# A change to a kernel

A Trainium2 kernel in Tile. Each change is traced through the code before it is run; then its result is given, and at the end why.

## The inputs

From the reference program:

~~~python
D_MODEL = 1024
BATCH = 1
SEQ = 256
DEPTH = 2
CONV_WIDTH = D_MODEL // 2
CONV_HEADS = 8
CONV_K = 3
POOL_WIDTH = D_MODEL // 2
POOL_WINDOWS = (2, 4, 8, 16)
POOL_GROUPS = len(POOL_WINDOWS)
POOL_GROUP_DIM = POOL_WIDTH // POOL_GROUPS
MIX_WIDTH = CONV_WIDTH + POOL_WIDTH
IN_COLS = 4 * CONV_WIDTH + 2 * POOL_WIDTH
NORM_EPS = 1e-6
N_MIXERS = 4
HEAD_DIM = 64
Q_BLOCK = 128
D_FF = 2816
EPS = 1e-6
NEG = -1e30
FORCE = 1e9
NSA_HQ = 16
NSA_HKV = 4
CMP_BLOCK = 32
CMP_STRIDE = 16
CMP_HIDDEN = 256
SEL_BLOCK = 64
SEL_TOPK = 16
NSA_WINDOW = 512
NSA_IN = NSA_HQ * HEAD_DIM + 6 * NSA_HKV * HEAD_DIM + 3 * NSA_HQ
DIFF_H = 8
DIFF_IN = 3 * DIFF_H * 2 * HEAD_DIM
GDN_H = 8
GDN_DK = 128
GDN_DV = 128
GDN_CONV = 4
GDN_CHUNK = 64
GDN_QKV = GDN_H * (2 * GDN_DK + GDN_DV)
GDN_IN = GDN_QKV + 2 * GDN_H + GDN_H * GDN_DV
SWA_HQ = 16
SWA_HKV = 4
SWA_WINDOW = 128
SWA_IN = (SWA_HQ + 2 * SWA_HKV) * HEAD_DIM
f32 = jnp.float32
_drawn_inputs = setup_inputs
def setup_inputs(seed=0):
    out = dict(first_inputs(seed))
    for name, value in second_inputs(seed + 1).items():
        if name != "x":
            out[name + "_2"] = value
    return out
def setup_inputs(seed=0):
    import zlib
    import numpy as np
    out = dict(_drawn_inputs(seed))
    spreads = {}
    factors = {'g_post': 2.785,
     'ffn1_norm_2': 5.364,
     'mix_norm_2': 3.338,
     'ffn2_norm_2': 6.351,
     'nsa_q_norm_2': 8.0,
     'nsa_k_norm_2': 8.0,
     'nsa_cmp_pos_2': 8.0,
     'diff_q_norm_2': 5.885,
     'diff_k_norm_2': 7.162,
     'diff_subln_2': 7.621}
    for name, (base, spread) in spreads.items():
        noise = np.random.default_rng([zlib.crc32(name.encode()), seed]).standard_normal(out[name].shape)
        drawn = base * np.exp(spread * noise) if base else spread * noise
        out[name] = __import__('jax').numpy.asarray(drawn.astype(out[name].dtype))
    for name, factor in factors.items():
        out[name] = (out[name] * factor).astype(out[name].dtype)
    return out
~~~

## The kernel

This version passes the check below. Parts that the changes do not touch are left out, as marked.

~~~python
import math
from contextlib import ExitStack
import numpy as np
import concourse.bass as bass
import concourse.tile as tile
from concourse import mybir
from concourse._compat import with_exitstack
F32 = mybir.dt.float32
F32R = mybir.dt.float32r
I32 = mybir.dt.int32
AF = mybir.ActivationFunctionType
ALU = mybir.AluOpType
AX = mybir.AxisListType
T = 256
# ... lines 15 to 17 left out
NFF = DFF // 128
# ... lines 19 to 24 left out
NSLOPE = [2.0 ** (-8.0 * i / 16) for i in range(1, 17)]
DSLOPE = [2.0 ** (-8.0 * i / 8) for i in range(1, 9)]
LAM_INIT = 0.8 - 0.6 * math.exp(-0.3)
RING_RAW, RING_HI, RING_LO = 4, 3, 3
CW = 2048
NKM = 6
GAP_WIN = 2
KMAN = 0
DTAIL = ((0, 2), (1, 2), (2, 2), (3, 2), (0, 3), (1, 3), (2, 3), (3, 3))
DPREP = (7, 11, 13)
DORD = (("dqk", 0), ("dv", 0), ("dqk", 1), ("dqk", 2), ("dqk", 3), ("dv", 1))
DNORM = ((0, 1, 3, 5, 6),
         (0, 0, 2, 5, 6),
         (0, 0, 1, 4, 5),
         (0, 0, 1, 6, 6))
DSEQ = ("S0", "M0", "S1", "X0", "M1", "G0", "X1", "T0", "G1", "T1", "V0", "V1", "N1", "N2", "N3", "O")
DAT = ((15, 16, 16, 18, 18, 18, 18, 18, 18, 19, 19, 20, 22, 22, 26, 26),
       (30, 30, 31, 31, 32, 32, 32, 32, 32, 34, 34, 34, 35, 37, 38, 39),
# ... lines 43 to 48 stand in the diff
          ("gap", 0): [(1, 4, 1), (1, 5, 1), (1, 6, 1), (1, 7, 1)]}
ADA_PE = [(l, j) for v in ADA_AT.values() for l, j, pe in v if pe]
URG = 300
RS_A, RS_B, RS_C = 0.3755206278511626, -3.334403276049452, 4.9973733441164345
class Layout:
    def __init__(self):
        self.cols = {}
        self.n = 0
    def add(self, name, n):
        self.cols[name] = (self.n, n)
        self.n += n
CL = Layout()
for _n, _w in (("ident", 128), ("ones", 128), ("nbias", 384),
               ("cbias", 30), ("valid", 2), ("invalid", 2), ("corr", 64), ("nsl", 32), ("nsl4", 32), ("invs", 16), ("invd", 32)):
    CL.add(_n, _w)
PL = Layout()
for _n, _w in (("g_pre", 16), ("b_ada", 48), ("g_post", 16), ("ccol", 8), ("w_conv", 24), ("pool_scale", 8),
               ("ffn1", 16), ("mix", 16), ("ffn2", 16), ("kn0", 1), ("kn12", 2), ("qn", 1), ("dqn", 1), ("dkn", 1), ("subln", 1), ("pos", 32),
# ... lines 67 to 69 left out
def weave(prep, post):
    hi, lo = prep
    n, m = len(lo), len(post)
    out = list(hi)
    i = j = 0
    while i < n or j < m:
        if j < m and (i >= n or j * n <= i * m):
            out.append(post[j])
            j += 1
        else:
            out.append(lo[i])
            i += 1
    return out
class Stream:
    def __init__(self, nc, pool):
        self.nc, self.pool = nc, pool
        self.src, self.raw, self.hl, self.done = [], [], [], []
# ... lines 87 to 89 left out
    def add(self, ap, cols, split=True):
        self.src.append((ap, cols, split))
        self.raw.append(None)
        self.hl.append(None)
        self.done.append(False)
# ... lines 95 to 99 left out
            t = self.pool.tile([128, CW], F32, tag="raw", name=f"raw{i}", bufs=RING_RAW)
# ... lines 101 to 108 left out
    def ahead(self, i, n):
        while n and i + 1 < len(self.src):
            i += 1
            n -= self.src[i][2]
        return i
    def prep(self, upto):
        nc = self.nc
        hi, lo = [], []
        while self.npd <= min(upto, len(self.src) - 1):
# ... lines 118 to 122 left out
            def alloc(i=i):
                h = self.pool.tile([128, CW], F32R, tag="hi", name=f"hi{i}", bufs=RING_HI)
                l = self.pool.tile([128, CW], F32R, tag="lo", name=f"lo{i}", bufs=RING_LO)
                self.hl[i] = (h, l)
            npiece = 2 if cols >= 512 else 1
            w = cols // npiece
            for p in range(npiece):
                def fh(i=i, p=p, w=w, alloc=alloc):
                    if p == 0:
                        alloc()
                    sl = slice(p * w, (p + 1) * w)
                    nc.scalar.copy(self.hl[i][0][:, sl], self.raw[i][:, sl])
                def fl(i=i, p=p, w=w, last=(p == npiece - 1)):
                    h, l = self.hl[i]
                    sl = slice(p * w, (p + 1) * w)
                    nc.vector.tensor_tensor(l[:, sl], self.raw[i][:, sl], h[:, sl].bitcast(F32), op=ALU.subtract)
                    if last:
                        self.finish(i)
                hi.append(fh)
                lo.append(fl)
        return hi, lo
PHASES = ("first", 0, "nsa", 1, 2, "diff", 3)
@with_exitstack
def body(ctx: ExitStack, tc, d, out, phases=PHASES):
    nc = tc.nc
    V, A, PE = nc.vector, nc.scalar, nc.tensor
    sb = ctx.enter_context(tc.tile_pool(name="sb", bufs=1))
    ps = ctx.enter_context(tc.tile_pool(name="ps", bufs=1, space=bass.MemoryType.PSUM))
    st = Stream(nc, sb)
    def mm(o, lhsT, rhs, start, stop):
        PE.matmul(o, lhsT, rhs, start=start, stop=stop, skip_group_check=True)
    def mm3(o, wh, wl, ah, al, start, stop):
        mm(o, wh, ah, start, False)
        mm(o, wh, al, False, False)
        mm(o, wl, ah, False, stop)
    def t512(name, dt=F32):
        return sb.tile([128, 512], dt, tag="t512", name=name, bufs=8)
    def t256(name):
        return sb.tile([128, 256], F32, tag="t256", name=name, bufs=4)
    def tiny(name, n):
        return sb.tile([128, 64], F32, tag="tiny", name=name, bufs=12)[:, :n]
    def pmm(name):
        return ps.tile([128, 512], F32, tag="mm", name=name, bufs=4)
    def p_s(name):
        return ps.tile([128, 512], F32, tag="s", name=name, bufs=2)
    def p_pt(name):
        return ps.tile([128, 512], F32, tag="pt", name=name, bufs=1)
    def p_o(name):
        return ps.tile([128, 512], F32, tag="o", name=name, bufs=1)
    cst = sb.tile([128, CL.n], F32, name="cst")
    par = sb.tile([128, PL.n], F32, name="par")
    x = sb.tile([128, KD, T], F32, name="x")
    xhl = sb.tile([128, KD, 2, T], F32R, name="xhl")
    xh, xl = xhl[:, :, 0, :], xhl[:, :, 1, :]
    S2 = sb.tile([128, 512], F32, name="S2")
    rB = sb.tile([128, T], F32, name="rB")
    def C(name):
        o, n = CL.cols[name]
        return cst[:, o:o + n]
    def P(name):
        o, n = PL.cols[name]
        return par[:, o:o + n]
    regA = sb.tile([128, NFF * T], F32, tag="regA", name="regA0")
# ... lines 186 to 189 left out
    regB = sb.tile([128, NFF * T], F32R, tag="regB", name="regB0")
# ... lines 191 to 198 left out
    sid = {}
    def add(key, ap, cols, split=True):
        sid[key] = st.add(ap, cols, split)
    def add_first():
# ... lines 203 to 205 left out
        for nm, lo, hi in (("win", NKM, 12), ("wout", 0, 4), ("gap", 0, 1)):
            for j in range(lo, hi):
                if nm != "gap":
                    add((nm, 0, j), d[nm][0, j], 2048)
# ... lines 210 to 212 left out
                for l, i, pe in ADA_AT.get((nm, j), ()):
# ... lines 214 to 220 left out
    def add_ffn(n):
        for j in range(NFF):
            add(("fin", n, j), d["fin"][n, j], 2048)
        for j in range(4):
            for q, (k0, k1) in enumerate(FK):
                add(("fout", n, j, q), d["fout"][n, j, :, k0 * 256:k1 * 256], (k1 - k0) * 256)
    FK = ((0, 8), (8, 15), (15, 22))
    def add_nsa():
        for nm in ("kc", "vc"):
            add((nm,), d["n_" + nm], 2048)
        for nm in ("nk", "gt", "w1", "nq0", "w1b", "nv", "nq1"):
            if nm[:2] == "w1":
                o = 2 * (nm == "w1b")
                for i in range(o, o + 2):
                    add(("w1", i), d["n_w1"][i], 2048, False)
            elif nm == "gt":
                add(("gt",), d["n_gt"], 8 * 128)
            else:
                for i in range(2):
                    add((nm, i), d[nm][i], 2048)
# ... lines 241 to 244 left out
        for nm, g in DORD:
# ... lines 246 to 258 left out
    state = {"pend": [], "done": False}
    LA = 2
    def run(quanta, pre=(), bg=()):
        for f in pre:
            f()
        n, m, e = len(quanta), len(bg), 0
        for i, q in enumerate(quanta):
            q()
            while e < (i + 1) * m // n:
                bg[e]()
                e += 1
        while e < m:
            bg[e]()
            e += 1
# ... lines 273 to 277 left out
    def in_order(on):
        if on:
            state["man"] = tc.manual_schedule(engines=MAN)
            state["man"].__enter__()
        elif state.get("man"):
            state.pop("man").__exit__(None, None, None)
    def step(key, quanta, post, pre=(), extra_bg=(), keep=False):
        i = sid[key] if key is not None else None
        preps = st.prep(st.ahead(i, LA)) if i is not None else ([], [])
        pend = list(state["pend"])
# ... lines 288 to 290 left out
    def pair_quanta(pt, key, ah, al, ks, koff=0, first=True, last=True, order="j", per=4):
        seq = []
        if order == "j":
            seq = [(j, k) for j in range(2) for k in ks]
        else:
            seq = [(j, k) for k in ks for j in range(2)]
        out = []
        for a in range(0, len(seq), per):
            def f(a=a):
                h, l = st.hl[sid[key]]
                for n in range(a, min(a + per, len(seq))):
                    j, k = seq[n]
                    w = slice(k * 256 + j * 128, k * 256 + (j + 1) * 128)
                    if order == "j":
                        s_ = first and k == ks[0]
                    else:
                        s_ = first and n == 0
                    mm3(pt[:, j * 256:(j + 1) * 256], h[:, w], l[:, w], ah(k + koff), al(k + koff),
                        s_, last and k == ks[-1])
            out.append(f)
        return out
    def wide_quanta(pts, key, ab, ks, koff=0, first=True, last=True, order="j", per=4):
        seq = [(j, k) for j in range(2) for k in ks] if order == "j" else [(j, k) for k in ks for j in range(2)]
        out = []
        for a in range(0, len(seq), per):
            def f(a=a):
                h, l = st.hl[sid[key]]
                for j, k in seq[a:a + per]:
                    w = slice(k * 256 + j * 128, k * 256 + (j + 1) * 128)
                    both = ab(k + koff)
                    mm(pts[j], h[:, w], both, first and k == ks[0], False)
                    mm(pts[j][:, 0:256], l[:, w], both[:, 0:256], False, last and k == ks[-1])
# ... lines 323 to 330 left out
        V.tensor_tensor(a, y, y, op=ALU.mult)
        V.tensor_tensor(b, a, v, op=ALU.mult)
        V.scalar_tensor_tensor(a, b, RS_B, b, op0=ALU.add, op1=ALU.mult)
        V.scalar_tensor_tensor(y, a, RS_C, y, op0=ALU.add, op1=ALU.mult)
        V.tensor_tensor(a, y, y, op=ALU.mult)
# ... lines 336 to 338 left out
    def stats(halves, given=None):
# ... lines 340 to 387 left out
    def first():
# ... lines 389 to 414 left out
                def f():
                    r = st.raw[sid["ada", l, j]]
                    V.tensor_tensor_reduce(out=scr, in0=r[:, i * 1024:(i + 1) * 1024], in1=cact, scale=1.0, scalar=0.0,
                                           op0=ALU.mult, op1=ALU.add, accum_out=mod[:, l, 2 * j + i:2 * j + i + 1])
                    if i == 1:
                        st.finish(sid["ada", l, j])
                        ada_fin(l, j, mod[:, l, 2 * j:2 * j + 2])
# ... lines 422 to 425 left out
            def f():
                c["t"] = t256("hx")
                V.scalar_tensor_tensor(c["t"], x[:, k, :], G1[:, l, k:k + 1], rB, op0=ALU.mult, op1=ALU.mult)
                A.activation(xh[:, k, :], c["t"], AF.Identity, bias=SH[:, l, k:k + 1])
# ... lines 430 to 433 left out
        pp = [sb.tile([128, 384], F32, name=f"pp{i}", tag="P", bufs=5)[:, 0:16 + T] for i in range(2)]
# ... lines 435 to 442 left out
        def post_pool(pt, l, g):
            cell = {}
            def a():
# ... lines 446 to 453 left out
                s_ = 1
# ... lines 455 to 546 left out
        def y_quanta(pv, l, m):
            half, part = m % 2, 1 - m // 2
            seq = [(t_, i) for t_ in range(2) for i in range(4)]
            if m < 3:
                seq = [(t_, i) for i in range(4) for t_ in range(2)]
            out_ = []
            for a0 in range(0, 8, 2):
                def f(a0=a0):
                    h, lo = st.hl[sid["wout", l, m]]
                    for t_, i in seq[a0:a0 + 2]:
                        k = part * 4 + i
                        tsl = slice(k * 256 + t_ * 128, k * 256 + (t_ + 1) * 128)
                        w = slice(i * 512, (i + 1) * 512)
                        mm(pv[t_], yh[:, tsl], h[:, w], k == 4, False)
                        mm(pv[t_], yl[:, tsl], h[:, w], False, False)
                        mm(pv[t_], yh[:, tsl], lo[:, w], False, k == 3)
# ... lines 563 to 566 left out
            def f():
                r = st.raw[sid["ada", l, j]]
                p = cell["p"] = bank("ad")
                for k in range(8):
                    g = k % 3
                    mm(p[g * 32:(g + 1) * 32, 0:256], cst_c[:, k, :], r[:, k * 256:(k + 1) * 256], k < 3, k > 4)
                t_ = cell["t"] = t256("adr")
                A.copy(t_[0:96], p[0:96, 0:256])
                st.finish(sid["ada", l, j])
# ... lines 576 to 581 left out
        def ada_at(nm, j):
            fs = []
# ... lines 584 to 598 left out
        hi, lo = st.prep(sid["wk", 0])
# ... lines 600 to 604 left out
                def f(i=i):
                    h, l = st.hl[sid["wk", k]]
                    for j in range(2):
                        w = slice(i * 256 + j * 128, i * 256 + (j + 1) * 128)
                        mm3(kpt[i][:, j * 256:(j + 1) * 256], h[:, w], l[:, w], X_H(k), X_L(k), k == 0 and j == 0, k == 7)
# ... lines 610 to 617 left out
        for l in range(2):
# ... lines 619 to 634 left out
            for j in range(NKM if l == 0 else 0, 12):
# ... lines 636 to 643 left out
                post = win_post(pt, j)
# ... lines 645 to 672 left out
    def boundary():
        pend = state["pend"]
        cut = len(pend) - 3
        state["pend"] = []
        return pend[:cut], pend[cut:]
    def ffn(n, gnext, final=False):
        half = NFF // 2
        gab = [sb.tile([128, half, 2, T], F32R, tag=f"reg{r}", name=f"g{r}{n}") for r in "AB"]
        gg = lambda k: gab[k // half][:, k % half]
        def post_in(pt, j):
# ... lines 683 to 691 left out
            def b():
                s_ = t256("si")
# ... lines 694 to 703 left out
        for j in range(NFF):
            key = ("fin", n, j)
            pt = [pmm("fin"), pmm("fin")]
            pre, late = (), []
            if j == 0:
                pre, late = boundary()
# ... lines 710 to 755 left out
    def tok_quanta(pv, key, half, ahead=False):
        seq = [(t_, i) for t_ in range(2) for i in range(4)]
        if ahead:
            seq = [(t_, i) for i in range(4) for t_ in range(2)]
        out_ = []
        for a0 in range(0, 8, 2):
            def f(a0=a0):
                h, l = st.hl[sid[key]]
                for t_, i in seq[a0:a0 + 2]:
                    k = half * 4 + i
                    tsl = slice(t_ * 128, (t_ + 1) * 128)
                    w = slice(i * 512, (i + 1) * 512)
                    mm(pv[t_], xh[:, k, tsl], h[:, w], k == 0, False)
                    mm(pv[t_], xl[:, k, tsl], h[:, w], False, False)
                    mm(pv[t_], xh[:, k, tsl], l[:, w], False, k == 7)
            out_.append(f)
        return out_
    def norm_tok(pv, mul, dst, nm):
# ... lines 774 to 792 left out
            def f():
                p = p_pt(nm + "T")
                for j in range(2):
                    for t_ in range(2):
                        PE.transpose(p[:, j * 256 + t_ * 128:j * 256 + (t_ + 1) * 128],
                                     cell["qn"][t_][:, (2 * n + j) * 128:(2 * n + j + 1) * 128], C("ident"))
                dst[n](p)
            return f
        return [a, b, c, e(0), e(1)]
    def tr_unit(u, bank=None):
        def f():
            p = p_pt("PT") if bank is None else bank
            for i in range(3):
                PE.transpose(p[:, i * 128:(i + 1) * 128], u["s"][:, i * 128:(i + 1) * 128], C("ident"))
            s_ = sb.tile([128, 384], F32, tag="PT", name="PTs", bufs=3)
            A.copy(s_, p[:, 0:384])
            u["pt"] = s_
        return f
    def pipeline(units, lag_x=1, lag_t=2, lag_v=3):
        n = len(units)
        slots = []
        for s_ in range(n + lag_v):
            sl = []
            if s_ < n:
                sl += [units[s_]["S"], units[s_]["M"], units[s_]["X"]]
            if 0 <= s_ - lag_x < n:
                sl += [units[s_ - lag_x]["G"]]
            if 0 <= s_ - lag_t < n:
                sl += [units[s_ - lag_t]["T"]]
            if 0 <= s_ - lag_v < n:
                sl += [units[s_ - lag_v]["V"]]
            slots.append([f for f in sl if f is not None])
        return slots
    def post_res(pt, j, gnext):
        def a():
            xx = x[:, 2 * j:2 * j + 2, :].rearrange("p k t -> p (k t)")
            V.tensor_tensor(xx, pt, xx, op=ALU.add)
        return [a] + post_x(j, gnext)
    def out_proj(key, oh, ol, gnext, plan):
        pts = [None] * 4
        def oq(j, ch):
            def part(k):
                def f():
                    if pts[j] is None:
                        pts[j] = pmm(f"op{j}")
                    h, l = st.hl[sid[key, ch]]
                    kk = 2 * ch + k
                    o = slice(kk * 256, (kk + 1) * 256)
                    for m in range(2):
                        w = slice(k * 768 + (2 * j + m) * 128, k * 768 + (2 * j + m + 1) * 128)
                        mm3(pts[j][:, m * 256:(m + 1) * 256], h[:, w], l[:, w], oh[:, o], ol[:, o],
                            kk == 0 and m == 0, kk == 7)
                return f
            def last(k):
                def f():
                    if pts[3] is None:
                        pts[3] = pmm("op3")
                    h, l = st.hl[sid[key, 4]]
                    o = slice(k * 256, (k + 1) * 256)
                    for m in range(2):
                        w = slice(k * 256 + m * 128, k * 256 + (m + 1) * 128)
                        mm3(pts[3][:, m * 256:(m + 1) * 256], h[:, w], l[:, w], oh[:, o], ol[:, o], k == 0 and m == 0, k == 7)
                return f
            return [last(2 * ch), last(2 * ch + 1)] if j == 3 else [part(0), part(1)]
        def res(j):
            return [lambda i=i: post_res(pts[j], j, gnext)[i]() for i in range(4)]
        for qs, upto, bg, post in plan:
            pend, state["pend"] = state["pend"], []
            hi, lo = st.prep(st.ahead(sid[key, 1], upto)) if upto else ([], [])
            qs = [q for j, ch in qs for q in oq(j, ch)]
            run(qs, (), weave((hi, lo), pend + [urgent(f) for f in bg]))
            state["pend"] = [f for j in post for f in res(j)]
        state["pend"] = state["pend"] + stats(2)
    def nsa():
        ra = sb.tile([128, NFF * T], F32, tag="regA", name="nsaA")
        rb = sb.tile([128, NFF * T], F32R, tag="regB", name="nsaB")
        oh, ol = rb[:, 0:2048], rb[:, 2048:4096]
# ... lines 870 to 882 left out
        def init():
            V.tensor_scalar(gk0, P("kn0"), P("qn"), 0.125, op0=ALU.mult, op1=ALU.mult)
            V.tensor_scalar(gq, P("kn12"), P("qn"), 0.125, op0=ALU.mult, op1=ALU.mult)
# ... lines 886 to 890 left out
        def post_c(pt, pi):
            def a():
                rv = rB[:, None, :]
                lo = c2[pi][0:64].rearrange("p (a b) t -> p a b t", b=2)
                hi = c2[pi][64:128].rearrange("p (a b) t -> p a b t", b=2)
                V.tensor_tensor(lo[:, :, 0, 1:257], two(pt)[0:64], rv[0:64].to_broadcast([64, 2, T]), op=ALU.mult)
                V.tensor_tensor(hi[:, :, 1, 0:256], two(pt)[64:128], rv[64:128].to_broadcast([64, 2, T]), op=ALU.mult)
                nc.gpsimd.dma_start(hi[:, :, 0, 0:256], lo[:, :, 0, 1:257])
                nc.gpsimd.dma_start(lo[:, :, 1, 1:257], hi[:, :, 1, 0:256])
            return [a]
        def fill_kcp(half):
            def f():
                kp = []
                for pi in range(2):
                    t_ = t512("kcp")
                    nc.gpsimd.memset(t_[:, 480:484], 0.0)
                    src = c2[pi][:, :, 1:257].rearrange("p h (n j two) -> p two j h n", two=2, j=8)[:, 0]
                    dst = t_[:, 0:480].rearrange("p (i h n) -> p i h n", i=8, h=4)
                    pos = P("pos")[:, pi * 16 + half * 8:pi * 16 + half * 8 + 8]
                    for h in range(4):
                        V.tensor_tensor(dst[:, :, h], src[:, :, h, half:half + 15],
                                        pos[:, :, None].to_broadcast([128, 8, 15]), op=ALU.add)
                    kp.append(t_)
                cell["kcp", half] = kp
            return f
        def w1_q(half):
            out_ = []
            for a0 in range(0, 8, 2):
                def f(a0=a0):
                    if half == 0 and a0 == 0:
                        cell["hid"] = p_s("hid")
                    for i in (a0, a0 + 1):
                        for pi in range(2):
                            r = st.raw[sid["w1", 2 * half + pi]]
                            mm(cell["hid"][pi * 64:(pi + 1) * 64, 0:256], cell["kcp", half][pi][:, i * 60:i * 60 + 64],
                               r[:, i * 256:(i + 1) * 256], half == 0 and i == 0, half == 1 and i == 7)
                    if a0 == 6:
                        st.finish(sid["w1", 2 * half])
                        st.finish(sid["w1", 2 * half + 1])
                out_.append(f)
# ... lines 931 to 941 left out
        def hid_t():
            p = p_s("hidT")
            for f_ in range(2):
                PE.transpose(p[:, f_ * 128:(f_ + 1) * 128], cell["g"][:, f_ * 128:(f_ + 1) * 128], C("ident"))
# ... lines 946 to 948 left out
        def ktilde_a():
            p = p_s("kt")
            for f_ in range(2):
                mm(p[:, 0:64], P("w2k")[:, f_ * 128:(f_ + 1) * 128], hk[:, f_], f_ == 0, f_ == 1)
# ... lines 953 to 958 left out
            for f_ in range(2):
                mm(p[:, 0:64], hv[:, f_].rearrange("p h n -> p (h n)"), P("w2v")[:, f_ * 64:(f_ + 1) * 64],
# ... lines 961 to 963 left out
        def ktilde_b():
            p = p_s("ksn")
            mm(p[:, 0:60], C("ones")[0:64, :], cell["ksq"][0:64, :], True, True)
            v, y, a_, b_ = (t256(n_)[:, 0:60] for n_ in ("kv", "ky", "ka", "kb"))
            V.tensor_scalar(v, p[:, 0:60], 1.0 / 64, EPS, op0=ALU.mult, op1=ALU.add)
            rsqrt(y, v, (a_, b_))
            for n_ in range(2):
                pa = slice(n_ * 64, n_ * 64 + 64)
                hd = lambda t_: t_[pa].rearrange("p (i n c) -> p n i c", i=2, n=2)[:, n_]
                V.scalar_tensor_tensor(ksel[pa, :, 0:15], hd(cell["kk"]), gk0[pa], hd(y), op0=ALU.mult, op1=ALU.mult)
        pre, late = boundary()
        pt = pmm("kc")
        step(("kc",), pair_quanta(pt, ("kc",), X_H, X_L, range(8), order="k"), late + [init] + post_c(pt, 0), pre=pre)
        pt = pmm("vc")
        step(("vc",), pair_quanta(pt, ("vc",), X_H, X_L, range(8)), post_c(pt, 1) + [fill_kcp(0), fill_kcp(1)])
        def k_dst(b):
            def f(p):
                o = ksel[:, :, 16:272] if b == 0 else kwin
                A.activation(o, two(p), AF.Copy, scale=gq[:, b:b + 1])
            return f
        def q_dst(g):
            return lambda p: A.copy(qhat[g], p)
        def group(key, post, ahead=False, bg0=(), bg1=()):
            pv = [pmm(key + "0"), pmm(key + "1")]
            step((key, 0), tok_quanta(pv, (key, 0), 0, ahead), [], extra_bg=bg0)
            step((key, 1), tok_quanta(pv, (key, 1), 1), post(pv), extra_bg=bg1)
        def post_v(pv):
            def f():
                for t_ in range(2):
                    A.activation(vv[:, t_ * 512:(t_ + 1) * 512], pv[t_], AF.Copy, scale=tok["r"][:, t_:t_ + 1])
            return [f]
        def gt_q():
            p = p_s("gt")
            h, l = st.hl[sid["gt",]]
            for k in range(8):
                w = slice(k * 128, (k + 1) * 128)
                mm3(p[:, 0:256], h[:, w], l[:, w], X_H(k), X_L(k), k == 0, k == 7)
# ... lines 1001 to 1005 left out
        def post_gt2():
            p = p_s("gtT")
            for t_ in range(2):
                PE.transpose(p[:, t_ * 48:(t_ + 1) * 48], cell["gs"][0:48, t_ * 128:(t_ + 1) * 128],
                             C("ident")[0:48, 0:48])
            A.activation(gts, p[:, 0:96], AF.Tanh, scale=0.5)
            V.tensor_scalar(gts, gts, 0.5, 0.5, op0=ALU.mult, op1=ALU.add)
        dl = []
        def post_nk(pv):
            f = norm_tok(pv, None, [k_dst(0), k_dst(1)], "nk")
            dl.extend(f[3:])
            return f[:3]
        group("nk", post_nk)
        step(("gt",), [gt_q], [post_gt, post_gt2])
# ... lines 1020 to 1026 stand in the diff
        def cmp_units(g):
            u = {}
            def b(us):
                s_ = sb.tile([128, 128], F32, tag="ge", name="sc", bufs=3)[:, 0:120].rearrange(
                    "p (t h n) -> p t h n", t=2, h=4)
                s8 = s_.rearrange("p t h n -> p (t h) n")
                u["s8"] = s8
                return s_
            def b1():
                s8 = u["s8"]
                mx = tiny("cmx", 8)
                V.tensor_reduce(mx, s8, axis=AX.X, op=ALU.max)
                V.tensor_scalar(mx, mx, CLAMP, None, op0=ALU.max)
                V.tensor_tensor(s8, s8, mx[:, :, None].to_broadcast([128, 8, 15]), op=ALU.subtract)
                sl = C("nsl")[:, g * 8:(g + 1) * 8]
                V.tensor_tensor(s8, s8, sl[:, :, None].to_broadcast([128, 8, 15]), op=ALU.mult)
                A.activation(s8, s8, AF.Exp)
            def b2():
# ... lines 1045 to 1048 left out
                V.tensor_tensor(lt, lt, C("invalid")[:, :, None].to_broadcast([128, 2, 4]), op=ALU.add)
# ... lines 1050 to 1052 left out
                V.tensor_tensor(rt, rt, C("valid")[:, :, None].to_broadcast([128, 2, 4]), op=ALU.mult)
# ... lines 1054 to 1056 left out
            def c():
                p = p_pt("pct")
                for t_ in range(2):
                    PE.transpose(p[:, t_ * 128:(t_ + 1) * 128], pcp[g % 2][:, t_ * 128:(t_ + 1) * 128], C("ident"))
                s_ = sb.tile([128, 384], F32, tag="PT", name="PCs", bufs=3)
                V.tensor_copy(s_[:, 0:256], p[:, 0:256])
                u["pt"] = s_
# ... lines 1064 to 1066 left out
            return b, b1, b2, c, e
        def pair_unit(g, i, b, cmp_b):
            us = [{}, {}]
            slopes = [NSLOPE[(2 * i + n) * 4 + g] for n in range(2)]
            W = (slice(0, 128), slice(128, 384))
            c0 = 16 if b == 0 else 0
            WS = ((0, 128 + c0), (128 + c0, 384 + 2 * c0))
            kk = ksel if b == 0 else kwin
            qo = i * 256
            def S():
                for u in us:
                    u["p"] = p_s("S")
                for t_, (s0, s1) in enumerate(WS):
                    for n, u in enumerate(us):
                        pa = slice(n * 64, n * 64 + 64)
                        mm(u["p"][:, s0:s1], qhat[g][pa, qo + t_ * 128:qo + (t_ + 1) * 128],
                           kk[pa, i, 0:s1 - s0], True, True)
            def M():
                mx = tiny("mx", 4)
                nb = C("nbias")
                if b == 0:
                    if i == 0:
                        cell["sc", g] = cmp_b(us)
                    cb = C("cbias").rearrange("p (t n) -> p t n", t=2)
                    for n, u in enumerate(us):
                        V.tensor_tensor(cell["sc", g][:, :, 2 * i + n],
                                        u["p"][:, 0:288].rearrange("p (t n) -> p t n", t=2)[:, :, 0:15], cb, op=ALU.add)
                for n, u in enumerate(us):
                    u["s"] = sb.tile([128, 384], F32, tag="P", name="P", bufs=5)
                    for t_, w in enumerate(W):
                        ws = slice(WS[t_][0] + c0, WS[t_][1])
# ... lines 1098 to 1100 left out
                nm_ = tiny("nm", 4)
                o = (g * 2 + i) * 4
                V.tensor_tensor(nm_, mx, C("nsl4")[:, o:o + 4], op=ALU.mult)
                us[0]["nm"] = nm_
            def X():
                l = tiny("l", 4)
                for n, u in enumerate(us):
                    for t_, w in enumerate(W):
                        q = 2 * n + t_
                        A.activation(u["s"][:, w], u["s"][:, w], AF.Exp, bias=us[0]["nm"][:, q:q + 1],
                                     scale=slopes[n], accum_out=l[:, q:q + 1])
                us[0]["l"] = l
            def G():
                rc = tiny("rc", 4)
                V.reciprocal(rc, us[0]["l"])
                rv = rc.rearrange("p (n t) -> p n t", n=2)
                gv = gts.rearrange("p (t kv g b) -> p kv t g b", t=2, kv=4, g=4)[:, 2 * i:2 * i + 2, :, g, 1 + b]
                V.tensor_tensor(rv, rv, gv, op=ALU.mult)
                for n, u in enumerate(us):
                    for t_, w in enumerate(W):
                        V.tensor_scalar(u["s"][:, w], u["s"][:, w], rc[:, 2 * n + t_:2 * n + t_ + 1], None, op0=ALU.mult)
            def Tr():
                if "ptb" not in cell:
                    cell["ptb"] = pmm("ptb")
# ... lines 1125 to 1131 stand in the diff
                for kb in range(2):
                    for n, u in enumerate(us):
# ... lines 1134 to 1140 stand in the diff
                w = slice(g * 512, (g + 1) * 512)
                A.copy(oh[:, w], obank[g])
# ... lines 1143 to 1173 stand in the diff
        oh, ol = rb[:, 0:2048], rb[:, 2048:4096]
        vv = ra[:, 0:2048]
        hat = [ra[:, 2048 + (g % 3) * 1024:2048 + (g % 3 + 1) * 1024] for g in range(4)]
        gk = sb.tile([128, 1], F32, name="gk")
        nlam = sb.tile([128, 1], F32, name="nlam")
        gsub = sb.tile([128, 1], F32, name="gsub")
        def init():
            V.tensor_scalar(gk, P("dkn"), P("dqn"), 0.125, op0=ALU.mult, op1=ALU.mult)
            lm = P("lam").rearrange("p (a b c) -> p a b c", a=2, b=2)
            pr = t256("lamp")[:, 0:128].rearrange("p (a c) -> p a c", a=2)
            V.tensor_tensor(pr, lm[:, :, 0], lm[:, :, 1], op=ALU.mult)
            ls = tiny("ls", 2)
            V.tensor_reduce(ls, pr, axis=AX.X, op=ALU.add)
            A.activation(ls, ls, AF.Exp)
            V.tensor_tensor(nlam, ls[:, 1:2], ls[:, 0:1], op=ALU.subtract)
            V.tensor_scalar(nlam, nlam, -LAM_INIT, None, op0=ALU.add)
            V.tensor_scalar(gsub, P("subln"), 1.0 - LAM_INIT, None, op0=ALU.mult)
        W = (slice(0, 128), slice(128, 384))
        def post_v(pv, vh):
            def f():
                for t_ in range(2):
                    A.activation(vv[:, t_ * 1024 + vh * 512:t_ * 1024 + (vh + 1) * 512], pv[t_], AF.Copy,
                                 scale=tok["r"][:, t_:t_ + 1])
            return f
# ... lines 1198 to 1200 left out
        def heads(i):
            c = {"s": [None, None]}
            def S(n):
                def f():
                    ps_ = [p_s("S"), p_s("S")]
                    for t_, w in enumerate(W):
                        for u in range(2):
                            pa = slice(u * 64, u * 64 + 64)
                            mm(ps_[u][:, w], hat[i][pa, n * 256 + t_ * 128:n * 256 + (t_ + 1) * 128],
                               hat[i][pa, 512 + n * 256:512 + n * 256 + (t_ + 1) * 128], True, True)
                    c["p", n] = ps_
                return f
            def M(n):
                def f():
                    if n == 0:
                        c["mx"], c["nm"], c["l"] = tiny("mx", 8), tiny("nm", 8), tiny("l", 8)
                    c["s"][n] = []
                    for u in range(2):
                        t = sb.tile([128, 384], F32, tag="P", name="P", bufs=5)
                        c["s"][n].append(t)
                        for t_, w in enumerate(W):
                            q = n * 4 + u * 2 + t_
                            V.tensor_tensor_reduce(out=t[:, w], in0=c["p", n][u][:, w], in1=C("nbias")[:, w], scale=1.0,
                                                   scalar=-3e38, op0=ALU.add, op1=ALU.max, accum_out=c["mx"][:, q:q + 1])
                    w = slice(n * 4, n * 4 + 4)
                    V.tensor_scalar(c["nm"][:, w], c["mx"][:, w], -DSLOPE[2 * i + n], None, op0=ALU.mult)
                return f
            def X(n):
                def f():
                    for u in range(2):
                        for t_, w in enumerate(W):
                            q = n * 4 + u * 2 + t_
                            A.activation(c["s"][n][u][:, w], c["s"][n][u][:, w], AF.Exp, bias=c["nm"][:, q:q + 1],
                                         scale=DSLOPE[2 * i + n], accum_out=c["l"][:, q:q + 1])
                return f
            def G(n):
                def f():
                    if n == 0:
                        c["rc"], c["ra"] = tiny("rc", 8), tiny("rat", 4)
                    w = slice(n * 4, n * 4 + 4)
                    V.reciprocal(c["rc"][:, w], c["l"][:, w])
                    ra = c["ra"][:, n * 2:n * 2 + 2]
                    V.scalar_tensor_tensor(ra, c["l"][:, n * 4:n * 4 + 2], nlam, c["rc"][:, n * 4 + 2:n * 4 + 4],
                                           op0=ALU.mult, op1=ALU.mult)
                    s0, s1 = c["s"][n]
                    for t_, w in enumerate(W):
                        V.scalar_tensor_tensor(s0[:, w], s1[:, w], ra[:, t_:t_ + 1], s0[:, w], op0=ALU.mult, op1=ALU.add)
                return f
            def Tr(n):
                def f():
                    p = p_pt("PT")
                    for j in range(3):
                        PE.transpose(p[:, j * 128:(j + 1) * 128], c["s"][n][0][:, j * 128:(j + 1) * 128], C("ident"))
                    c["pt", n] = sb.tile([128, 384], F32, tag="PT", name="PTs", bufs=3)
                    A.copy(c["pt", n], p[:, 0:384])
                return f
            def Av(n):
                def f():
                    if n == 0:
                        c["o"] = p_o("dO")
                    p, o, pt_ = c["o"], n * 256, c["pt", n]
                    v = lambda kb: vv[:, kb * 1024 + (2 * i + n) * 128:kb * 1024 + (2 * i + n + 1) * 128]
                    mm(p[:, o:o + 128], pt_[:, 0:128], v(0), n == 0, True)
                    mm(p[:, o + 128:o + 256], pt_[:, 128:256], v(0), False, False)
                    mm(p[:, o + 128:o + 256], pt_[:, 256:384], v(1), False, True)
                return f
            def N1():
                c["ss"] = tiny("sv", 4)
                sq = t512("dsq")
                for q in range(4):
                    w = slice(q * 128, (q + 1) * 128)
# ... lines 1272 to 1282 left out
            def N3():
                o = c["os"] = t512("dOs")
                for q in range(4):
                    w = slice(q * 128, (q + 1) * 128)
                    A.activation(o[:, w], c["o"][:, w], AF.Copy, scale=c["f"][:, q:q + 1])
            def O():
                p = p_pt("OT")
                for q in range(4):
                    w = slice(q * 128, (q + 1) * 128)
                    PE.transpose(p[:, w], c["os"][:, w], C("ident"))
                w = slice(i * 512, (i + 1) * 512)
                A.activation(oh[:, w], p, AF.Copy, scale=gsub)
                V.scalar_tensor_tensor(ol[:, w], p, gsub, oh[:, w].bitcast(F32), op0=ALU.mult, op1=ALU.subtract)
            return {"S0": S(0), "S1": S(1), "M0": M(0), "M1": M(1), "X0": X(0), "X1": X(1), "G0": G(0), "G1": G(1),
                    "T0": Tr(0), "T1": Tr(1), "V0": Av(0), "V1": Av(1), "N1": N1, "N2": N2, "N3": N3, "O": O}
        slots = {}
        def at(s_, f):
            slots.setdefault(s_, []).append(f)
        pre, late = boundary()
        hd = [heads(i) for i in range(4)]
        for n, f in zip((2, 3, 4, 6), late + [init]):
            at(n, f)
# ... lines 1305 to 1307 left out
        for nm, g in DORD:
            pv = [pmm(nm + "0"), pmm(nm + "1")]
            for half in range(2):
                key = (nm, g, half) if nm == "dqk" else (nm, 2 * g + half)
                hi, lo = st.prep(st.ahead(sid[key], LA))
                qs = tok_quanta(pv, key, half, nm == "dqk" and g == 0 and half == 0)
                for j, q in enumerate(qs):
                    q()
                    for f in hi[j::4]:
                        f()
                    for f in slots.get(n, ()):
                        f()
                    for f in (lo[j // 2:j // 2 + 1] if j % 2 else ()):
                        f()
                    n += 1
            if nm == "dv":
                slots.setdefault(n, []).insert(0, post_v(pv, g))
            else:
                norm = norm_tok(pv, C("invd")[:, g * 8:(g + 1) * 8], qk_dst(g), f"d{g}")
                for f, o in zip(norm, DNORM[g]):
                    at(n + o, f)
                for k, o in zip(DSEQ, DAT[g]):
                    at(o, hd[g][k])
        O_H = lambda k: oh[:, k * 256:(k + 1) * 256]
        O_L = lambda k: ol[:, k * 256:(k + 1) * 256]
        pts = [None] * 4
        def oq(j, ch):
            def f():
                if pts[j] is None:
                    pts[j] = pmm(f"op{j}")
                h, l = st.hl[sid["do", ch]]
                for k in range(2):
                    for m in range(2):
                        w = slice(k * 1024 + (2 * j + m) * 128, k * 1024 + (2 * j + m + 1) * 128)
                        kk = 2 * ch + k
                        mm3(pts[j][:, m * 256:(m + 1) * 256], h[:, w], l[:, w], O_H(kk), O_L(kk),
                            kk == 0 and m == 0, kk == 7)
            return f
        plan = [(j, ch) for jj in (0, 2) for ch in (0, 1) for j in (jj, jj + 1)] + list(DTAIL)
        hi, lo = st.prep(sid["do", 2])
        sqs = []
        for m, (j, ch) in enumerate(plan):
            oq(j, ch)()
            if m in DPREP:
                h_, l_ = st.prep(st.ahead(sid["do", 2], DPREP.index(m) + 1))
                hi, lo = hi + h_, lo + l_
            if hi:
                hi.pop(0)()
            for f in slots.get(n, ()):
                f()
            if lo:
                lo.pop(0)()
            n += 1
            if ch == 3:
                ps_ = post_res(pts[j], j, P("ffn2")[:, 8:16])
                if j < 3:
                    slots.setdefault(n, []).extend(ps_[:-1])
                    sqs.append(ps_[-1])
# ... lines 1366 to 1398 left out
def _consts():
# ... lines 1400 to 1403 left out
    c["invs"] = np.tile(np.array([1.0 / NSLOPE[kv * 4 + g] for g in range(4) for kv in range(4)]), (128, 1))
# ... lines 1405 to 1411 left out
    for t0, c0, n in ((0, 0, 128), (128, 128, 256)):
# ... lines 1413 to 1474 left out
    for nm, o in (("kc", 1024), ("vc", 1280)):
# ... lines 1476 to 1513 left out
~~~

## The check

Each version is built for the chip and then run in the instruction-level simulator with its race detector on. The run must end, and the outputs must be finite and agree with the reference within bounds. A version can fail by a data race, a semaphore race, a deadlock, NaN or inf, wrong values, a read of memory that it has not written, or a refusal by the build. The simulator fills memory that was never written with NaN and refuses most reads of bytes that still belong to an earlier tile. Tile gives a tile its slot at its first write; tiles of one tag take their slots in the order in which the code first writes them, while other ready work may be reordered; a deadlock over slots is found when the kernel is built.

## Change 1, to the kernel above

~~~diff
--- before.py
+++ after.py
@@ -43,6 +43,11 @@
        (38, 38, 39, 39, 39, 39, 41, 41, 41, 45, 49, 49, 50, 53, 54, 54),
        (47, 47, 48, 48, 49, 49, 49, 50, 49, 52, 54, 54, 57, 58, 58, 58))
 ET = mybir.EngineType
+NPROD = (3, 3, 2, 3, 3, 2, 0, 2, 1, 0, 0, 2, 1, 0, 0, 2, 1, 2, 1)
+NEARLY = (0, 0, 1, 1)
+NNORM = (5, 5, 6, 6, 7)
+NVPOST = 2
+NSPLIT = (2, 3, 4, 0, 0, 0)
 MAN = {ET.PE, ET.DVE, ET.Activation}
 ADA_AT = {("win", 6): [(0, 8, 1)], ("win", 7): [(0, 9, 0)], ("win", 8): [(0, 10, 0)], ("win", 10): [(0, 11, 0), (1, 0, 1)],
           ("wout", 0): [(1, 1, 0), (1, 2, 0)], ("wout", 3): [(1, 3, 0)],
@@ -1020,7 +1025,6 @@
         step(("w1", 1), w1_q(0), dl)
         group("nq0", lambda pv: norm_tok(pv, C("invs")[:, 0:8], [q_dst(0), q_dst(1)], "nq0"))
         step(("w1", 3), w1_q(1), [gelu, hid_t, ktilde_a, ktilde_b])
-        group("nv", post_v)
         obank = {}
         def gate_view(g, b):
             return gts.rearrange("p (t kv g b) -> p t kv g b", t=2, kv=4, g=4)[:, :, :, g, b]
@@ -1125,7 +1129,7 @@
                 for u, bank in zip(us, (None, cell["ptb"])):
                     tr_unit(u, bank)()
             def Av():
-                if i == 0 and b == 0:
+                if i == 0 and b == 1:
                     obank[g] = p_o("O")
                 o = obank[g]
                 vo = b * 256 + i * 128
@@ -1134,7 +1138,7 @@
                         mm(o[n * 64:(n + 1) * 64, i * 256 + kb * 128:(i + 1) * 256],
                            vv[:, kb * 512 + vo + n * 64:kb * 512 + vo + (n + 1) * 64],
                            u["pt"][:, 0:256] if kb == 0 else u["pt"][:, 256:384],
-                           i == 0 and b == 0 and kb == 0, kb == 1)
+                           i == 0 and b == 1 and kb == 0, kb == 1)
             return {"S": S, "M": M, "X": X, "G": G, "T": Tr, "V": Av}
         def evac(g):
             def f():
@@ -1143,31 +1147,93 @@
                 V.tensor_tensor(ol[:, w], obank[g], oh[:, w].bitcast(F32), op=ALU.subtract)
             return f
         cmps = [cmp_units(g) for g in range(4)]
-        units = [pair_unit(g, i, b, cmps[g][0]) for g in range(4) for b in range(2) for i in range(2)]
-        slots = pipeline(units, 1, 2, 3)
-        seq = {g: [] for g in range(4)}
-        mark = {}
-        for s_, sl in enumerate(slots):
-            g, r = s_ // 4, s_ % 4
-            lst = seq[min(g, 3)]
-            lst += sl
-            if g < 4 and r == 1:
-                lst.append(cmps[g][1])
-            elif g < 4 and r == 2:
-                lst += [cmps[g][2], cmps[g][3]]
-            if r == 2 and g >= 1:
-                lst += [cmps[g - 1][4], evac(g - 1)]
-                mark.setdefault(g, len(lst))
-        group("nq1", lambda pv: norm_tok(pv, C("invs")[:, 8:16], [q_dst(2), q_dst(3)], "nq1"),
-              bg0=seq[0][:len(seq[0]) // 2], bg1=seq[0][len(seq[0]) // 2:])
-        pend_, state["pend"] = state["pend"], []
-        run([], (), weave(([], pend_), seq[1]))
-        cut = mark[3]
-        c_ = range(3)
-        out_proj("no", oh, ol, P("ffn2")[:, 0:8],
-                 [([(j, 0) for j in c_], 1, seq[2], ()), ([(j, 1) for j in c_], 2, seq[3][:cut], ()),
-                  ([(j, 2) for j in c_], 3, seq[3][cut:], ()), ([(0, 3)], 0, (), (0,)), ([(1, 3)], 4, (), (1,)),
-                  ([(2, 3)], 0, (), (2,)), ([(3, ch) for ch in range(4)], 5, (), (3,))])
+        units = [pair_unit(g, i, b, cmps[g][0]) for g in range(4) for b in (1, 0) for i in range(2)]
+        prods = []
+        def quarters(fs, preps):
+            hi, lo = preps
+            for j, f in enumerate(fs):
+                prods.append((f, hi[j::len(fs)], lo[j::len(fs)]))
+        post = {}
+        for nm in ("nv", "nq1"):
+            pv = []
+            for half in range(2):
+                fs = tok_quanta(pv, (nm, half), half)
+                if half == 0:
+                    fs[0] = lambda f=fs[0], pv=pv, nm=nm: (pv.extend([pmm(nm + "0"), pmm(nm + "1")]), f())
+                quarters(fs, st.prep(st.ahead(sid[nm, half], LA)))
+            post[nm] = post_v(pv) if nm == "nv" else norm_tok(pv, C("invs")[:, 8:16], [q_dst(2), q_dst(3)], "nq1")
+        pts = [None] * 4
+        def oq(j, ch):
+            def f():
+                if pts[j] is None:
+                    pts[j] = pmm(f"op{j}")
+                h, l = st.hl[sid["no", 4 if j == 3 else ch]]
+                for k in (2 * ch, 2 * ch + 1):
+                    o = slice(k * 256, (k + 1) * 256)
+                    for m in range(2):
+                        c0 = k * 256 + m * 128 if j == 3 else (k % 2) * 768 + (2 * j + m) * 128
+                        mm3(pts[j][:, m * 256:(m + 1) * 256], h[:, c0:c0 + 128], l[:, c0:c0 + 128], oh[:, o], ol[:, o],
+                            k == 0 and m == 0, k == 7)
+            return f
+        for n, (ch, js) in enumerate(((0, (0, 1, 2)), (1, (0, 1, 2)), (2, (0, 1, 2)), (0, (3,)), (1, (3,)), (2, (3,)))):
+            quarters([oq(j, ch) for j in js], st.prep(sid["no", NSPLIT[n]]) if NSPLIT[n] else ([], []))
+        slots = {}
+        def at(n, *fs):
+            slots.setdefault(n, []).extend(fs)
+        early, state["pend"] = state["pend"], []
+        for n, f in zip(NEARLY, early):
+            at(n, f)
+        for n, f in zip(NNORM, post["nq1"]):
+            at(n, f)
+        at(NVPOST, *post["nv"])
+        for g in range(4):
+            b2, c = cmps[g][2:4]
+            at(4 * g + 4, b2)
+            at(4 * g + 5, c)
+        in_order(True)
+        n = 0
+        for s_ in range(len(units) + 3):
+            todo = prods[n:n + NPROD[s_]]
+            n += NPROD[s_]
+            lows = []
+            for f, hi, lo in todo:
+                f()
+                for q in hi:
+                    q()
+                lows += lo
+            if s_ >= 3:
+                units[s_ - 3]["V"]()
+                if s_ % 4 == 2:
+                    cmps[s_ // 4 - 1][4]()
+                    evac(s_ // 4 - 1)()
+            if 1 <= s_ <= len(units):
+                units[s_ - 1]["G"]()
+            if 2 <= s_ < len(units) + 2:
+                units[s_ - 2]["T"]()
+            for q in lows[:len(lows) // 2]:
+                q()
+            for f in slots.pop(s_, ()):
+                f()
+            if s_ < len(units):
+                for w in "SMX":
+                    units[s_][w]()
+                if s_ % 4 == 3:
+                    cmps[s_ // 4][1]()
+            for q in lows[len(lows) // 2:]:
+                q()
+        assert n == len(prods) and not slots, (n, len(prods), slots)
+        hi, lo = st.prep(st.ahead(sid["no", 4], 2))
+        tail = weave((hi, lo), [])
+        for j in range(4):
+            oq(j, 3)()
+            run([], tail[j::4])
+            if j < 3:
+                run([], state["pend"])
+            else:
+                late = state["pend"]
+            state["pend"] = post_res(pts[j], j, P("ffn2")[:, 0:8])
+        state["pend"] = late + state["pend"] + stats(2)
+        in_order(False)
     def diff():
         ra = sb.tile([128, NFF * T], F32, tag="regA", name="difA")
         rb = sb.tile([128, NFF * T], F32R, tag="regB", name="difB")
~~~

### Trace

1. The diff, hunk by hunk.
   - Constants: `NPROD` (19 entries), `NEARLY`, `NNORM`, `NVPOST`, `NSPLIT`.
   - `group("nv", post_v)` goes; its two stream chunks and its two "mm" PSUM tiles move into the new loop.
   - `Av`: `obank[g]` (tag "o", one bank) now starts at `i == 0 and b == 1`.
   - Tail of `nsa`: `pipeline` and `out_proj` are replaced by a list `prods`, a slot table and a hand-written loop under `in_order(True)`. Tags touched include "mm" (4 banks), "s" (2), "pt" (1), "o" (1), and in SBUF "hi"/"lo" (3 each), "P" (5), "PT" (3), "tiny" (12).

2. Do the counts fit? `nv` gives 4+4 entries, `nq1` 4+4, the `oq` list 3+3+3+1+1+1, so 28. Running sums of `NPROD` for s_=0..18: 3, 6, 8, 11, 14, 16, 16, 18, 19, 19, 19, 21, 22, 22, 22, 24, 25, 27, 28. The assert's count holds. The last slot keys are 16 and 17 (b2 and c for g=3), both popped. That closes it.

3. Is `ksel[:, :, 0:15]` written before its first reader? `early` should be `[gelu, hid_t, ktilde_a, ktilde_b]`, the post list of the `("w1", 3)` step, placed at slots 0, 0, 1, 1. `ktilde_b` therefore runs at s_=1. Units are ordered (b=1,i=0), (b=1,i=1), (b=0,i=0), (b=0,i=1); units 0 and 1 read `kwin`, and the first `ksel` reader is unit 2 at s_=2. The new order `for b in (1, 0)` closes this.

4. Accumulation in `obank`. At s_=3 unit 0 (g=0,b=1,i=0) allocates it and issues the starting matmuls for both n, which write different partition halves. Units 1, 2, 3 accumulate at s_=4, 5, 6; `cmps[0][4]` and `evac(0)` follow V at s_=6. Unit 4 takes the single "o" bank at s_=7, after the evacuation. At the end, unit 15 has V at s_=18, then `evac(3)`. The moved start condition matches the new first unit. The body of `e` is left out. Nothing fails in the printed lines.

5. `vv` and `qhat`. `post_v` sits at slot 2, after prods 6 and 7 (s_=2); the first V is at s_=3. The `nq1` products end with prod 15 at s_=5; its norm functions run at 5, 5, 6, 6, 7, so `qhat[2]` and `qhat[3]` are written by s_=7 and unit 8 reads at s_=8. Closed.

6. The weight rings (3 slots). `LA = 2` means the `nq0` steps have prepared both `nv` chunks. `nq1_0` is allocated after prod 0; `nq1_1` after prod 4, on the slot of `nv_0`, whose last reader is prod 3. `no0` comes after prod 8 (`nv_1` ends at 7), `no1` after 12 (`nq1_0` ends at 11), `no2` after 16 (`nq1_1` ends at 15), `no3` after 19 (`no0` ends at 18), `no4` after 22 (`no1` ends at 21). In the tail, the second fin chunk first writes at j=2, after `oq(2,3)`, the last reader of `no3`. Each reuse has its reader earlier in code order, so this ring does not block.

7. Do `oh` reads follow the evacuations? Prod 16 at s_=7 follows `evac(0)` at 6; prod 19 at s_=11 follows `evac(1)` at 10; prod 22 at s_=15 follows `evac(2)` at 14. `oq(j,3)` runs after s_=18. Closed.

8. "PT" holds three: two per `Tr`, plus one from `c` at s_=4g+5; V and `e` read theirs before the next `Tr`. "P" holds two units, four of five tiles, because T of unit s-2 precedes M of unit s. Both fit.

9. Do the "mm" banks (`bufs=4`) fit? First writes in code order: nv0 and nv1 at s_=0 or shortly after, `ptb` at s_=2 (first `Tr`), nq10 and nq11 at s_=3, op0 and op1 at s_=7, op2 at s_=8, op3 at prod 25.
   - nq11 and op0 reuse the nv banks, whose reads in `post_v` come at s_=2.
   - op1 and op2 reuse the nq1 banks, whose norm should have read them by s_=6; the printed part of `e` reads `cell["qn"]` rather than `pv`, and the lines of a to c are left out.
   - From s_=8 on, the four holders are `ptb`, op0, op1, op2.

10. When do these four end? `if "ptb" not in cell: cell["ptb"] = pmm("ptb")` makes one tile for all sixteen units, and `zip(us, (None, cell["ptb"]))` uses it in every `Tr`. Its final accessors are unit 15's transposes and the copy after them. `2 <= s_ < len(units) + 2` with `units[s_ - 2]["T"]()` puts that at s_=17. op0 to op2 are still accumulating: k=7 comes from `oq(j, 3)` in the tail, and `post_res` reads them later still.

11. When does op3 ask for a bank? The running sum before s_=17 is 25, so `todo` at s_=17 is prods 25 and 26. Prod 25 is `oq(3, 0)`: `pts[j] = pmm("op3")` followed at once by `mm3`. The loop calls `f()` for `todo` before it reaches `units[s_ - 2]["T"]()`. So op3's first matmul stands in PE order before unit 15's transposes into `ptb`.

12. Could the scheduler move the transposes ahead? The loop runs between `in_order(True)` and `in_order(False)`, which enter `tc.manual_schedule(engines=MAN)`, and `MAN = {ET.PE, ET.DVE, ET.Activation}`. PE keeps the written order. op3's matmul needs one of four banks. `ptb` frees only after a PE transpose queued behind that matmul; op0 to op2 free only after PE matmuls in the tail, also behind it. No other holder can let go. The wait closes on itself, independent of timing.

13. Forecast. The count, operand order, rings and `obank` start all close. The bank demand at s_=17 is five tiles for four "mm" slots in a fixed PE order, certain on every schedule and met while slots are assigned, before any value is computed. The version is expected to stop in a slot deadlock at build.

Verdict before the run: it deadlocks (chance of passing: 5 in 100).

### Result

The version deadlocked.

~~~text
DeadlockException: Deadlock detected!
Tile op3_5930 (needed by I-5931, InstMatmult from kernel.py::158) is waiting for a slot of tag 'mm' of pool 'ps' (bufs=4); all of that tag's slots are held by op0_5314, op1_5330, op2_5405, ptb_4980.
Tile raw116_6025 (needed by I-6026, InstDMACopy from kernel.py::106) is waiting for a slot of tag 'raw' of pool 'sb' (bufs=4); all of that tag's slots are held by raw112_5170, raw113_5403, raw114_5645, raw115_5886.
If the tiles on a line above must be live at the same time, raise bufs= for their tag or give some of them another tag.
  line 1575, in kernel: with _tile.TileContext(nc) as tc:
~~~

## Trying a fix

Steps 10 to 12 found this: `op3_5930`, needed by I-5931, is prod 25 at s_=17; `op0_5314`, `op1_5330`, `op2_5405` and `ptb_4980` hold all four "mm" slots. The `raw116_6025` line likely follows from it. `NPROD[17]` must release nothing before unit 15's transposes.

~~~diff
--- before.py
+++ after.py
@@ -44,5 +44,5 @@
        (47, 47, 48, 48, 49, 49, 49, 50, 49, 52, 54, 54, 57, 58, 58, 58))
 ET = mybir.EngineType
-NPROD = (3, 3, 2, 3, 3, 2, 0, 2, 1, 0, 0, 2, 1, 0, 0, 2, 1, 2, 1)
+NPROD = (3, 3, 2, 3, 3, 2, 0, 2, 1, 0, 0, 2, 1, 0, 0, 2, 1, 0, 3)
 NEARLY = (0, 0, 1, 1)
 NNORM = (5, 5, 6, 6, 7)
~~~

The sum stays 28. Prods 25 to 27 now run at s_=18, after unit 15's transposes and the copy out of `ptb` at s_=17, so op3 inherits that bank while op0 to op2 stay live. They read only groups 0 to 2 of `oh` and carry no preps, so the rings keep their order. The raw wait should clear once Activation and DVE move on. The remaining risk is a fault in the tail or in left-out lines that the deadlock hid. Chance of passing: 85 in 100.

The patched version passed the check.

The pass bears out that the claim for `op3` came one trip too early, and the raw wait, which the try held to be a likely consequence, went away with it. The patch cures the fault: at `s_` = 18 the bank of `ptb` can be released. It gives up prods 25 and 26 as PE work ahead of unit 15's transposes, and the rest of the change stays. Sending both transposes of unit 15 through `p_pt` is another place, untested; the patched version was not run on a chip.

## Why change 1 failed

The deciding rule comes from the message and the code: when all slots of its tag are held, a tile waits until one is released, and if every holder's release is queued behind the waiter on an ordered engine, or depends on work queued there, none ever comes. The earlier kernel also shared `ptb` among all units, but this part of it was not under `in_order(True)`, which change 1 adds, so PE's order there was not fixed; besides, `op3` came in the last entry of the `out_proj` plan, after `seq[3][cut:]` had issued the last transposes.

On a chip. The build stops while the instructions are being ordered, so no program exists and nothing reaches a chip.

The trace in hindsight. The forecast was right. Steps 11 and 12 decided it, on the lifetimes set out in steps 9 and 10. Step 3 rests on left-out lines for the contents of `early`; step 4, and step 8 for `e`, rest on a left-out body; step 9 leaves a to c of the norm open. The message settles step 9's doubt, since no `nv` or `nq1` bank is among the holders. The pass of the patched version supports the rings, the evacuation order and the accumulation of steps 4 to 8, with the products of the last two trips shifted.

To carry over. When a change interleaves two streams under a fixed engine order, list every tile of a shared tag that is live at each first write, long-lived scratch such as `ptb` included. Where those tiles already fill the tag's slots, check that the last use of at least one of them does not stand or depend on anything behind the new claim.
